# A change to a kernel

A Trainium2 kernel in Tile. Each change is traced through the code before it is run; then its result is given, and at the end why.

## The inputs

From the reference program:

~~~python
D_MODEL = 1024
BATCH = 1
SEQ = 512
DEPTH = 2
N_MIXERS = 2
N_HEADS = 16
HEAD_DIM = D_MODEL // N_HEADS
Q_BLOCK = 128
CONV_WIDTH = 3
D_FF = 4 * D_MODEL
PLE_DIM = 256
N_ATTN = (DEPTH + 1) // 2
N_CONV = DEPTH // 2
RMS_EPS = 1e-6
NEG_INF = -1e30
kernel_name = "fox_shortconv_hybrid_trunk"
_drawn_inputs = setup_inputs
def setup_inputs(seed: int = 0) -> dict:
    key = jax.random.key(seed)
    ks = jax.random.split(key, 14)
    f32 = jnp.float32
    nrm = lambda k, shape, scale: jax.random.normal(k, shape, f32) * scale
    x = jax.random.normal(ks[0], (BATCH, SEQ, D_MODEL), f32)
    p = jax.random.normal(ks[1], (DEPTH, BATCH, SEQ, PLE_DIM), f32)
    norm_g = 1.0 + nrm(ks[2], (DEPTH, 6, D_MODEL), 0.05)
    w_attn_in = nrm(ks[3], (N_ATTN, D_MODEL, 3 * D_MODEL + N_HEADS), D_MODEL ** -0.5)
    b_forget = 2.0 + nrm(ks[4], (N_ATTN, N_HEADS), 0.5)
    w_attn_out = nrm(ks[5], (N_ATTN, D_MODEL, D_MODEL), D_MODEL ** -0.5)
    w_conv_in = nrm(ks[6], (N_CONV, D_MODEL, 3 * D_MODEL), D_MODEL ** -0.5)
    conv_w = nrm(ks[7], (N_CONV, CONV_WIDTH, D_MODEL), CONV_WIDTH ** -0.5)
    w_conv_out = nrm(ks[8], (N_CONV, D_MODEL, D_MODEL), D_MODEL ** -0.5)
    w_mlp_up = nrm(ks[9], (DEPTH, D_MODEL, D_FF), D_MODEL ** -0.5)
    w_mlp_down = nrm(ks[10], (DEPTH, D_FF, D_MODEL), D_FF ** -0.5)
    w_ple_proj = nrm(ks[11], (DEPTH, PLE_DIM, D_MODEL), PLE_DIM ** -0.5)
    w_ple_gate = nrm(ks[12], (DEPTH, D_MODEL, D_MODEL), D_MODEL ** -0.5)
    return {"x": x, "p": p, "norm_g": norm_g, "w_attn_in": w_attn_in,
            "b_forget": b_forget, "w_attn_out": w_attn_out, "w_conv_in": w_conv_in,
            "conv_w": conv_w, "w_conv_out": w_conv_out, "w_mlp_up": w_mlp_up,
            "w_mlp_down": w_mlp_down, "w_ple_proj": w_ple_proj, "w_ple_gate": w_ple_gate}
def setup_inputs(seed=0):
    import zlib
    import numpy as np
    out = dict(_drawn_inputs(seed))
    spreads = {}
    factors = {}
    for name, (base, spread) in spreads.items():
        noise = np.random.default_rng([zlib.crc32(name.encode()), seed]).standard_normal(out[name].shape)
        drawn = base * np.exp(spread * noise) if base else spread * noise
        out[name] = __import__('jax').numpy.asarray(drawn.astype(out[name].dtype))
    for name, factor in factors.items():
        out[name] = (out[name] * factor).astype(out[name].dtype)
    return out
~~~

## The kernel

This version passes the check below.

~~~python
from contextlib import ExitStack
import concourse.bass as bass
import concourse.tile as tile
from concourse import mybir
from concourse._compat import with_exitstack
from concourse.masks import make_identity
F32 = mybir.dt.float32
F32R = mybir.dt.float32r
I32 = mybir.dt.int32
AF = mybir.ActivationFunctionType
ALU = mybir.AluOpType
PSUM = bass.MemoryType.PSUM
DRAM = bass.MemoryType.DRAM
P = 128
D = 1024
S = 512
H = 16
HD = 64
FF = 4096
KT = D // P
NB = S // P
UNIT = 2048
EPS = 1e-6
NEG = -1e30
MAGIC = float(0x5F3759DF)
PUT_OFF = 26000
V_CHUNKS = ((0, 384), (384, 384), (768, 272))
class Pair:
    def __init__(self, hi, lo):
        self.hi, self.lo = hi, lo
    def at(self, view):
        return Pair(view(self.hi), view(self.lo))
@with_exitstack
def trunk(ctx: ExitStack, tc, x, pT, g, wv, wqk, bf, wo, wci, cw, wco, wup, wdn, wpp, wpg, out):
    nc = tc.nc
    pool = lambda name, bufs, **k: ctx.enter_context(tc.tile_pool(name=name, bufs=bufs, **k))
    consts = pool("consts", 1)
    raws = pool("raws", 2)
    units = pool("units", 4)
    normed = pool("normed", 1)
    pages = pool("pages", 42)
    small = pool("small", 8)
    psum = pool("psum", 8, space=PSUM)
    dram = pool("dram", 1, space=DRAM)
    def page(name, dtype=F32):
        return pages.tile([P, S + 4], dtype, tag="pg", name=name)
    def bank(name):
        return psum.tile([P, S], F32, tag="ps", name=name)
    def stat(name, n=1, dtype=F32):
        return small.tile([P, n], dtype, tag=f"st{n}", name=name, bufs=32 if n == 1 else 8)
    ident = consts.tile([P, P], F32, tag="ident", name="ident")
    make_identity(nc, ident)
    order, ready, begun = [], {}, [0]
    def plan(key, src, view):
        order.append((key, src, view))
    def prepare(upto):
        while begun[0] < min(upto, len(order)):
            key, src, view = order[begun[0]]
            w = src.shape[-1]
            n = begun[0]
            begun[0] += 1
            raw = raws.tile([P, UNIT], F32, tag="raw", name=f"raw{n}")
            nc.sync.dma_start(raw[:, :w], src)
            u = units.tile([P, 2, UNIT], F32R, tag="unit", name=f"unit{n}")
            for c in (slice(0, w // 2), slice(w // 2, w)):
                split(u[:, 0, c], u[:, 1, c], raw[:, c])
            ready[key] = Pair(view(u[:, 0, :w]), view(u[:, 1, :w]))
    where = {}
    def unit(key, ahead=2):
        if not where:
            where.update({k: n for n, (k, _, _) in enumerate(order)})
        prepare(where[key] + 1 + ahead)
        return ready[key]
    cols = lambda k: (lambda t: t.rearrange("p (k c) -> p k c", k=k))
    for l in range(2):
        if l == 0:
            for c, (_, width) in enumerate(V_CHUNKS):
                for kg in range(2):
                    plan(("v", c, kg), wv[c][kg], cols(4))
            for i in range(KT):
                plan(("qk", i), wqk[i], cols(KT))
            for n in range(2):
                for kg in range(2):
                    plan(("o", n, kg), wo[2 * n + kg], cols(4))
        else:
            for i in range(0, KT, 2):
                plan(("cu", i), wci[3 * (i // 2)], cols(KT))
                plan(("b", i), wci[3 * (i // 2) + 1], cols(KT))
                plan(("cu", i + 1), wci[3 * (i // 2) + 2], cols(KT))
            for n in range(2):
                for kg in range(2):
                    plan(("co", n, kg), wco[2 * n + kg], cols(4))
        for gr in range(8):
            for j in range(2):
                plan(("up", l, 2 * gr + j), wup[16 * l + 2 * gr + j], cols(KT))
            for n in range(2):
                plan(("dn", l, gr, n), wdn[16 * l + 2 * gr + n], cols(4))
        plan(("pp", l), wpp[l], cols(2))
        for n in range(2):
            for kg in range(2):
                plan(("pg", l, n, kg), wpg[4 * l + 2 * n + kg], cols(4))
    streamed, later = [0], []
    def put_off(key, work, columns=PUT_OFF):
        later.append((streamed[0] + columns, key, work))
    def due():
        while later and later[0][0] <= streamed[0]:
            later.pop(0)[2]()
    def need(*keys):
        while any(k in keys for _, k, _ in later):
            later.pop(0)[2]()
    def mm3(ps, a, b, start, stop):
        nc.tensor.matmul(ps, a.hi, b.hi, start=start, stop=False)
        nc.tensor.matmul(ps, a.lo, b.hi, start=False, stop=False)
        nc.tensor.matmul(ps, a.hi, b.lo, start=False, stop=stop)
        streamed[0] += 3 * ps.shape[-1]
        due()
    def split(hi, lo, src):
        nc.scalar.copy(hi, src)
        nc.vector.tensor_tensor(out=lo, in0=src, in1=hi.bitcast(F32), op=ALU.subtract)
    def gain(l, i):
        ts = [page(f"g{l}_{i}_{n}") for n in range(2)]
        for n in range(2):
            nc.sync.dma_start(
                ts[n][:, :S],
                g[6 * l + i : 6 * l + i + 1, n * S : (n + 1) * S].partition_broadcast(P),
            )
        return ts
    def rstd(parts, name):
        v, t = stat(f"{name}_v"), stat(f"{name}_t")
        nc.vector.tensor_tensor(out=t, in0=parts[0], in1=parts[1], op=ALU.add)
        nc.vector.tensor_scalar(
            out=v, in0=t, scalar1=1.0 / D, scalar2=EPS, op0=ALU.mult, op1=ALU.add
        )
        i = stat(f"{name}_i", dtype=I32)
        nc.vector.tensor_scalar(
            out=i, in0=v.bitcast(I32), scalar1=1, scalar2=None, op0=ALU.logical_shift_right
        )
        yi = stat(f"{name}_yi", dtype=I32)
        nc.vector.tensor_scalar(
            out=yi, in0=i, scalar1=-1.0, scalar2=MAGIC, op0=ALU.mult, op1=ALU.add
        )
        y = yi.bitcast(F32)
        for r in range(3):
            y2, a, n = stat(f"{name}_s{r}"), stat(f"{name}_a{r}"), stat(f"{name}_y{r}")
            nc.vector.tensor_tensor(out=y2, in0=y, in1=y, op=ALU.mult)
            nc.vector.scalar_tensor_tensor(
                out=a, in0=y2, scalar=-0.5, in1=v, op0=ALU.mult, op1=ALU.mult
            )
            nc.vector.scalar_tensor_tensor(
                out=n, in0=a, scalar=1.5, in1=y, op0=ALU.add, op1=ALU.mult
            )
            y = n
        return y
    def squares(src, name):
        ss = stat(name)
        junk = page(f"{name}_j")
        nc.scalar.activation(junk[:, :S], src, AF.Square, accum_out=ss)
        return ss
    def pre_norm(t, xs, gB, hT, name, now=False):
        r = rstd([squares(xs[n][:, :S], f"{name}_q{n}_{t}") for n in range(2)], f"{name}_r{t}")
        hs = []
        for n in range(2):
            h = page(f"{name}_h{t}_{n}")
            nc.vector.scalar_tensor_tensor(
                out=h[:, :S], in0=xs[n][:, :S], scalar=r, in1=gB[n][:, :S],
                op0=ALU.mult, op1=ALU.mult,
            )
            hs.append(h)
        def turn():
            for n in range(2):
                ps = bank(f"{name}_p{t}_{n}")
                for j in range(4):
                    nc.tensor.transpose(
                        ps[:, j * P : (j + 1) * P], hs[n][:, j * P : (j + 1) * P], ident
                    )
                to = lambda h: h[:, 4 * n : 4 * n + 4, t * P : (t + 1) * P]
                split(to(hT.hi), to(hT.lo), ps.rearrange("p (j c) -> p j c", j=4))
        if now:
            turn()
        else:
            put_off(t, turn)
    def new_hT(name):
        return Pair(
            *(normed.tile([P, KT, S], F32R, tag=f"hT{s}", name=f"{name}{s}") for s in "hl")
        )
    def residual(t, ms, sums, xs, gB, name):
        r = rstd(sums, f"{name}_r{t}")
        for n in range(2):
            y = page(f"{name}_y{t}_{n}")
            nc.vector.scalar_tensor_tensor(
                out=y[:, :S], in0=ms[n], scalar=r, in1=gB[n][:, :S], op0=ALU.mult, op1=ALU.mult
            )
            nc.vector.tensor_tensor(
                out=xs[n][:, :S], in0=xs[n][:, :S], in1=y[:, :S], op=ALU.add
            )
    def load_x(name, t):
        xs = [page(f"{name}{t}_{n}") for n in range(2)]
        for n in range(2):
            nc.sync.dma_start(xs[n][:, :S], x[t * P : (t + 1) * P, n * S : (n + 1) * S])
        return xs
    def tokens(pair, k, t):
        return pair.at(lambda h: h[:, k, t * P : (t + 1) * P])
    def mixer_out(kind, lhs, xs, gB, then, opened):
        first = {}
        for n in range(2):
            ws = [unit((kind, n, kg)) for kg in range(2)]
            for t in range(NB):
                at = t in opened and n == 0
                ps = opened.pop(t) if at else bank(f"{kind}{n}_{t}")
                for k in range(KT - 1 if at else 0, KT):
                    w = ws[k // 4].at(lambda u: u[:, k % 4, :])
                    mm3(ps, lhs(k, t), w, k == 0, k == KT - 1)
                ss = squares(ps, f"{kind}s{n}_{t}")
                if n == 0:
                    m = page(f"{kind}m{t}")
                    nc.scalar.copy(m[:, :S], ps)
                    first[t] = (m[:, :S], ss)
                else:
                    m0, s0 = first.pop(t)
                    residual(t, (m0, ps), (s0, ss), xs[t], gB, f"{kind}r")
                    then(t)
    def attention(hT, start):
        tri = page("tri", F32R)
        ones = page("ones")
        nc.gpsimd.memset(ones[:, :S], 1.0)
        nc.gpsimd.affine_select(
            out=ones[:, :S], in_=ones[:, :S], compare_op=ALU.is_ge, fill=0.0, base=0,
            pattern=[[1, S]], channel_multiplier=-1,
        )
        nc.vector.tensor_copy(tri[:, :S], ones[:, :S])
        b_f = consts.tile([P, H], F32, tag="bf", name="b_f")
        vs = [units.tile([P, 2, UNIT], F32R, tag="unit", name=f"v{i}") for i in range(2)]
        logit = stat("logit", NB * H)
        for c, (c0, width) in enumerate(V_CHUNKS):
            n_v = min(width, D - c0)
            for t in range(NB):
                if c == 0:
                    start(t)
                    if t == NB - 1:
                        nc.sync.dma_start(b_f, bf[0:1, :].partition_broadcast(P))
                ws = [unit(("v", c, kg)) for kg in range(2)]
                ps = bank(f"v{c}_{t}")
                for k in range(KT):
                    w = ws[k // 4].at(lambda u: u[:, k % 4, :])
                    mm3(ps[:, :width], tokens(hT, k, t), w, k == 0, k == KT - 1)
                v = vs[t // 2][:, t % 2, :]
                i0, ni = c0 // P, n_v // P
                src = ps[:, :n_v].rearrange("p (i e d) -> p i e d", e=2, d=HD)
                block = v[:, i0 * 256 : (i0 + ni) * 256].rearrange("p (i r) -> p i r", i=ni)
                for e in range(2):
                    hi = block[:, :, 192 * e : 192 * e + HD]
                    lo = block[:, :, 64 + 64 * e : 128 + 64 * e]
                    split(hi, lo, src[:, :, e, :])
                if n_v < width:
                    nc.vector.tensor_tensor(
                        out=logit[:, t * H : (t + 1) * H], in0=ps[:, n_v:width], in1=b_f,
                        op=ALU.add,
                    )
        n_f = NB * H
        e, u, lg = stat("f_e", n_f), stat("f_u", n_f), stat("f_l", n_f)
        neg = stat("f_n", n_f)
        nc.vector.tensor_scalar(out=neg, in0=logit, scalar1=-1.0, scalar2=None, op0=ALU.mult)
        nc.vector.tensor_tensor(out=neg, in0=logit, in1=neg, op=ALU.min)
        nc.scalar.activation(e, neg, AF.Exp)
        nc.vector.tensor_scalar(out=u, in0=e, scalar1=1.0, scalar2=None, op0=ALU.add)
        nc.scalar.activation(lg, u, AF.Ln)
        rest, ru = stat("f_r", n_f), stat("f_ru", n_f)
        nc.vector.scalar_tensor_tensor(
            out=rest, in0=u, scalar=-1.0, in1=e, op0=ALU.add, op1=ALU.subtract
        )
        nc.vector.reciprocal(ru, u)
        nc.vector.tensor_tensor(out=rest, in0=rest, in1=ru, op=ALU.mult)
        nc.vector.tensor_tensor(out=lg, in0=lg, in1=rest, op=ALU.subtract)
        logf = stat("logf", n_f)
        nc.vector.scalar_tensor_tensor(
            out=logf, in0=logit, scalar=0.0, in1=lg, op0=ALU.min, op1=ALU.subtract
        )
        lf = Pair(stat("lf_h", n_f, F32R), stat("lf_l", n_f, F32R))
        split(lf.hi, lf.lo, logf)
        neg_c = dram.tile([H, S], F32, tag="neg_c", name="neg_c")
        c_q = consts.tile([P, n_f], F32, tag="c_q", name="c_q")
        c_T, neg_cT = page("c_T"), page("neg_cT")
        def sums_of_logs():
            ps_c = bank("ps_c")
            for b in range(NB):
                for half in (lf.hi, lf.lo):
                    nc.tensor.matmul(
                        ps_c[:H, b * P :], half[:, b * H : (b + 1) * H], tri[:, : S - b * P],
                        start=b == 0 and half is lf.hi, stop=b == NB - 1 and half is lf.lo,
                    )
            nc.vector.tensor_scalar(
                out=neg_cT[:H, :S], in0=ps_c[:H, :], scalar1=-1.0, scalar2=None, op0=ALU.mult
            )
            nc.sync.dma_start(neg_c, neg_cT[:H, :S])
            nc.vector.tensor_copy(c_T[:H, :S], ps_c[:H, :])
        def by_token():
            ps_q = bank("ps_q")
            for b in range(NB):
                nc.tensor.transpose(
                    ps_q[:, b * H : (b + 1) * H], c_T[:H, b * P : (b + 1) * P], ident[:H, :H]
                )
            nc.vector.tensor_copy(c_q, ps_q[:, :n_f])
        stacked, probs, outs = {}, {}, {}
        def project(i):
            w = unit(("qk", i))
            heads = [[page(f"{n}{i}_{e}", F32R) for n in ("qs", "kh", "kl")] for e in range(2)]
            stacked[i] = heads
            for s in range(2):
                ps = bank(f"qk{i}_{s}")
                for k in range(KT):
                    mm3(
                        ps, w.at(lambda u: u[:, k, s * P : (s + 1) * P]),
                        hT.at(lambda h: h[:, k, :]), k == 0, k == KT - 1,
                    )
                    if k < KT - 1:
                        yield
                for e in range(2):
                    a, b = slice(64 * e, 64 * e + 64), slice(64 - 64 * e, 128 - 64 * e)
                    q, kh, kl = heads[e]
                    if s == 0:
                        nc.scalar.mul(q[a, :S], ps[a, :], HD**-0.5)
                        nc.vector.scalar_tensor_tensor(
                            out=q[b, :S], in0=ps[a, :], scalar=HD**-0.5,
                            in1=q[a, :S].bitcast(F32), op0=ALU.mult, op1=ALU.subtract,
                        )
                    else:
                        split(kh[a, :S], kl[a, :S], ps[a, :])
                        for h in (kh, kl):
                            nc.sync.dma_start(h[b, :S].bitcast(F32), h[a, :S].bitcast(F32))
                yield
        def biases(i):
            both = page(f"pr{i}")
            for e in range(2):
                h = 2 * i + e
                long, rest = page(f"prl{h}"), page(f"prr{h}")
                places = [rest[:, 384:512], both[:, 256 * e : 256 * e + 256], rest[:, :384],
                          long[:, :S]]
                nck = page(f"nck{h}")
                nc.sync.dma_start(nck[:, :S], neg_c[h : h + 1, :].partition_broadcast(P))
                for b in range(NB):
                    n = (b + 1) * P
                    pr = places[b]
                    nc.gpsimd.tensor_tensor(
                        out=pr, in0=nck[:, :n],
                        in1=c_q[:, b * H + h : b * H + h + 1].to_broadcast([P, n]), op=ALU.add,
                    )
                    nc.gpsimd.affine_select(
                        out=pr[:, b * P : n], in_=pr[:, b * P : n], compare_op=ALU.is_ge,
                        fill=NEG, base=0, pattern=[[-1, P]], channel_multiplier=1,
                    )
                probs[h] = places
        def scores(h, b):
            q, kh, kl = stacked[h // 2][h % 2]
            n = (b + 1) * P
            nm = max(n, 256)
            pr = probs[h][b]
            ps = bank(f"sc{h}_{b}")
            qb = q[:, b * P : n]
            nc.tensor.matmul(ps[:, :nm], qb, kh[:, :nm], start=True, stop=False)
            nc.tensor.matmul(ps[:, :nm], qb, kl[:, :nm], start=False, stop=True)
            nmx, sm, rs = (stat(f"{s}{h}_{b}") for s in ("nmx", "sm", "rs"))
            nc.vector.tensor_tensor_reduce(
                out=pr, in0=ps[:, :n], in1=pr, scale=-1.0, scalar=3e38, op0=ALU.add,
                op1=ALU.min, accum_out=nmx,
            )
            nc.scalar.activation(pr, pr, AF.Exp, bias=nmx, scale=-1.0, accum_out=sm)
            nc.vector.reciprocal(rs, sm)
            nc.vector.tensor_scalar(out=pr, in0=pr, scalar1=rs, scalar2=None, op0=ALU.mult)
        turned, mixed = {}, {}
        def turn(h, j):
            ps = bank(f"pT{h}_{j}")
            for b in range(j, NB):
                nc.tensor.transpose(
                    ps[:, b * P : (b + 1) * P], probs[h][b][:, j * P : (j + 1) * P], ident
                )
            lo_q = min(j * P, S - 256)
            ph, pl = page(f"ph{h}_{j}", F32R), page(f"pl{h}_{j}", F32R)
            if lo_q < j * P:
                for z in (ph, pl):
                    nc.gpsimd.memset(z[:, lo_q : j * P].bitcast(F32), 0.0)
            split(ph[:, j * P : S], pl[:, j * P : S], ps[:, j * P :])
            turned[h, j] = (ph, pl)
        def mix(h, j):
            e = h % 2
            if j == 0:
                mixed[h] = bank(f"ps_o{h}")
                if e == 0:
                    outs[h // 2] = page(f"oT{h // 2}")
            ps_o = mixed[h]
            lo_q = min(j * P, S - 256)
            v = vs[j // 2][:, j % 2, h * P : (h + 1) * P]
            ph, pl = turned.pop((h, j))
            nc.tensor.matmul(ps_o[:, lo_q:], v, ph[:, lo_q:S], start=j == 0, stop=False)
            nc.tensor.matmul(ps_o[:, lo_q:], v, pl[:, lo_q:S], start=False, stop=j == NB - 1)
            if j == NB - 1:
                a, b = slice(64 * e, 64 * e + 64), slice(64 - 64 * e, 128 - 64 * e)
                o2 = page(f"o2{h}")
                nc.scalar.copy(o2[a, :S], ps_o[b, :])
                nc.vector.tensor_tensor(
                    out=outs[h // 2][a, :S], in0=ps_o[a, :], in1=o2[a, :S], op=ALU.add
                )
        banks_o = {}
        oT = []
        def split_o(k):
            if not oT:
                oT.append(new_hT("o"))
            split(oT[0].hi[:, k, :], oT[0].lo[:, k, :], outs.pop(k)[:, :S])
        def out_part(ts, ks):
            for k in ks:
                if k in outs:
                    split_o(k)
            ws = [unit(("o", 0, kg), ahead=0) for kg in range(2)]
            for t in ts:
                if t not in banks_o:
                    banks_o[t] = bank(f"o0_{t}")
                for k in ks:
                    w = ws[k // 4].at(lambda u: u[:, k % 4, :])
                    mm3(banks_o[t], tokens(oT[0], k, t), w, k == 0, False)
                    yield
        def steps(s):
            if s + 2 < KT:
                yield from project(s + 2)
            elif s == KT - 2:
                yield from out_part((0, 1), range(6))
            elif s == KT - 1:
                yield from out_part((2, 3), range(6))
                yield from out_part(range(4), (6,))
        for _ in project(0):
            pass
        sums_of_logs()
        LAG = 2
        n_steps = {**{s: 16 for s in range(-1, KT - 2)}, KT - 2: 12, KT - 1: 16}
        for s in range(-1, KT):
            if s == -1:
                main = project(1)
                for _ in range(8):
                    next(main)
                by_token()
                left = 8
            else:
                main, left = steps(s), n_steps[s]
            if s + 1 < KT:
                biases(s + 1)
            for c in range(8 + LAG):
                for _ in range(-(-left // max(8 - c, 1)) if c < 8 else left):
                    next(main, None)
                    left -= 1
                if s + 1 < KT and c < 8:
                    scores(2 * (s + 1) + c // 4, c % 4)
                if s >= 0 and c < 8:
                    turn(2 * s + c // 4, c % 4)
                if s >= 0 and c >= LAG:
                    mix(2 * s + (c - LAG) // 4, (c - LAG) % 4)
            for _ in main:
                pass
        split_o(KT - 1)
        return oT[0], banks_o
    def conv(hT):
        taps = consts.tile([P, KT, 3], F32, tag="taps", name="taps")
        nc.sync.dma_start(taps, cw)
        ys = []
        def project(key, s, name, lo, hi):
            w = unit(key)
            need(*range(lo // P, hi // P))
            ps = bank(name)
            for k in range(KT):
                mm3(
                    ps[:, : hi - lo], w.at(lambda u: u[:, k, s * P : (s + 1) * P]),
                    hT.at(lambda h: h[:, k, lo:hi]), k == 0, k == KT - 1,
                )
            return ps
        def gates(i, z, lo, hi):
            n = hi - lo
            c = project(("cu", i), 0, f"c{i}_{lo}", lo, hi)
            u = project(("cu", i), 1, f"u{i}_{lo}", lo, hi)
            cs = page(f"cs{i}_{lo}")
            nc.scalar.copy(cs[:, :n], c[:, :n])
            nc.vector.tensor_tensor(
                out=z[:, 2 + lo : 2 + hi], in0=u[:, :n], in1=cs[:, :n], op=ALU.mult
            )
        def finish(i, z, y, lo, hi):
            n = hi - lo
            b = project(("b", i - i % 2), i % 2, f"b{i}_{lo}", lo, hi)
            a = page(f"za{i}_{lo}")
            nc.scalar.mul(a[:, :n], z[:, 2 + lo : 2 + hi], taps[:, i, 2:3])
            for w in (1, 0):
                nc.vector.scalar_tensor_tensor(
                    out=a[:, :n], in0=z[:, w + lo : w + hi], scalar=taps[:, i, w : w + 1],
                    in1=a[:, :n], op0=ALU.mult, op1=ALU.add,
                )
            nc.vector.tensor_tensor(out=a[:, :n], in0=b[:, :n], in1=a[:, :n], op=ALU.mult)
            split(y.hi[:, lo:hi], y.lo[:, lo:hi], a[:, :n])
        for i0 in range(0, KT, 2):
            zs, both = [], []
            for i in (i0, i0 + 1):
                z = page(f"z{i}")
                nc.gpsimd.memset(z[:, 0:2], 0.0)
                zs.append(z)
                both.append(Pair(page(f"yh{i}", F32R), page(f"yl{i}", F32R)))
            for lo, hi in ((0, 256), (256, 512)) if i0 == 0 else ((0, 512),):
                gates(i0, zs[0], lo, hi)
                finish(i0, zs[0], both[0], lo, hi)
                gates(i0 + 1, zs[1], lo, hi)
                finish(i0 + 1, zs[1], both[1], lo, hi)
            ys += both
        return lambda k, t: ys[k].at(lambda h: h[:, t * P : (t + 1) * P])
    def mlp(l, hT, xs, gB, then):
        acc = {}
        def up(gr):
            hs = {}
            for lo, hi in ((0, 256), (256, 512)) if gr == 0 else ((0, 512),):
                n = hi - lo
                for f in range(4):
                    w = unit(("up", l, 2 * gr + f // 2))
                    need(*range(lo // P, hi // P))
                    ps = bank(f"up{l}_{gr}_{f}_{lo}")
                    for k in range(KT):
                        c0 = (f % 2) * P
                        mm3(
                            ps[:, :n], w.at(lambda u: u[:, k, c0 : c0 + P]),
                            hT.at(lambda h: h[:, k, lo:hi]), k == 0, k == KT - 1,
                        )
                    if f not in hs:
                        hs[f] = Pair(*(page(f"h{s}{l}_{gr}_{f}", F32R) for s in "hl"))
                    r = page(f"r{l}_{gr}_{f}_{lo}")
                    nc.scalar.activation(r[:, :n], ps[:, :n], AF.Relu)
                    nc.scalar.activation(hs[f].hi[:, lo:hi], r[:, :n], AF.Square)
                    sq = page(f"q{l}_{gr}_{f}_{lo}")
                    nc.vector.tensor_tensor(
                        out=sq[:, :n], in0=r[:, :n], in1=r[:, :n], op=ALU.mult
                    )
                    nc.vector.tensor_tensor(
                        out=hs[f].lo[:, lo:hi], in0=sq[:, :n],
                        in1=hs[f].hi[:, lo:hi].bitcast(F32), op=ALU.subtract,
                    )
            return hs
        def down(gr, hs, t, n):
            w = unit(("dn", l, gr, n))
            ps = bank(f"dn{l}_{gr}_{t}_{n}")
            for f in range(4):
                mm3(
                    ps, hs[f].at(lambda h: h[:, t * P : (t + 1) * P]),
                    w.at(lambda u: u[:, f, :]), f == 0, f == 3,
                )
            if gr == 0:
                acc[t, n] = page(f"acc{l}_{t}_{n}")
                nc.scalar.copy(acc[t, n][:, :S], ps)
            else:
                a = acc[t, n][:, :S]
                nc.vector.tensor_tensor(out=a, in0=ps, in1=a, op=ALU.add)
        for gr in range(8):
            hs = up(gr)
            if gr < 7:
                for n in range(2):
                    for t in range(NB):
                        down(gr, hs, t, n)
            else:
                for t in range(NB):
                    for n in range(2):
                        down(gr, hs, t, n)
                    fs = [acc[t, n][:, :S] for n in range(2)]
                    sums = [squares(f, f"fs{l}_{t}_{n}") for n, f in enumerate(fs)]
                    residual(t, fs, sums, xs[t], gB, f"mr{l}")
                    then(t)
    def ple(l, hT, xs, gB, then):
        ps_in = []
        for k in range(2):
            pr = Pair(page(f"pth{l}_{k}", F32R), page(f"ptl{l}_{k}", F32R))
            pt = page(f"pt{l}_{k}")
            nc.sync.dma_start(pt[:, :S], pT[l, :, k, :])
            split(pr.hi[:, :S], pr.lo[:, :S], pt[:, :S])
            ps_in.append(pr)
        wp = unit(("pp", l))
        first = {}
        for n in range(2):
            ws = [unit(("pg", l, n, kg)) for kg in range(2)]
            for t in range(NB):
                need(t)
                ps = bank(f"pg{l}_{n}_{t}")
                for k in range(KT):
                    w = ws[k // 4].at(lambda u: u[:, k % 4, :])
                    mm3(ps, tokens(hT, k, t), w, k == 0, k == KT - 1)
                gate = page(f"gate{l}_{n}_{t}")
                nc.scalar.activation(gate[:, :S], ps, AF.Sigmoid)
                pe = bank(f"pp{l}_{n}_{t}")
                for k in range(2):
                    mm3(
                        pe, ps_in[k].at(lambda h: h[:, t * P : (t + 1) * P]),
                        wp.at(lambda u: u[:, k, n * S : (n + 1) * S]), k == 0, k == 1,
                    )
                e = page(f"e{l}_{n}_{t}")
                nc.vector.tensor_tensor(out=e[:, :S], in0=pe, in1=gate[:, :S], op=ALU.mult)
                ss = squares(e[:, :S], f"es{l}_{n}_{t}")
                if n == 0:
                    first[t] = (e[:, :S], ss)
                else:
                    m0, s0 = first.pop(t)
                    residual(t, (m0, e[:, :S]), (s0, ss), xs[t], gB, f"er{l}")
                    then(t)
    first_x = {0: load_x("xa", 0)}
    g0 = gain(0, 0)
    first_x[1] = load_x("xa", 1)
    prepare(2)
    for t in (2, 3):
        first_x[t] = load_x("xa", t)
    hT = new_hT("a")
    lhs, opened = attention(
        hT, lambda t: pre_norm(t, first_x.pop(t), g0, hT, "n0", now=True)
    )
    oT = lhs
    lhs = lambda k, t: tokens(oT, k, t)
    kind = "o"
    xs = [load_x("xb", t) for t in range(NB)]
    for l in range(2):
        if l == 1:
            lhs, kind, opened = conv(hT), "co", {}
        g1, g2 = gain(l, 1), gain(l, 2)
        hT = new_hT(f"m{l}")
        mixer_out(
            kind, lhs, xs, g1, lambda t: pre_norm(t, xs[t], g2, hT, f"n2{l}"), opened
        )
        h2 = hT
        g3, g4 = gain(l, 3), gain(l, 4)
        hT = new_hT(f"p{l}")
        mlp(l, h2, xs, g3, lambda t: pre_norm(t, xs[t], g4, hT, f"n4{l}"))
        h4 = hT
        g5 = gain(l, 5)
        if l == 0:
            g0 = gain(1, 0)
            hT = new_hT("c")
            then = lambda t: pre_norm(t, xs[t], g0, hT, "n0b")
        else:
            def then(t):
                for n in range(2):
                    nc.sync.dma_start(
                        out[t * P : (t + 1) * P, n * S : (n + 1) * S], xs[t][n][:, :S]
                    )
        ple(l, h4, xs, g5, then)
def layout(x, p, norm_g, w_attn_in, b_forget, w_attn_out, w_conv_in, conv_w, w_conv_out,
           w_mlp_up, w_mlp_down, w_ple_proj, w_ple_gate):
    import numpy as np
    def tiles(w, k, c):
        K, C = w.shape
        t = w.reshape(K // (P * k), k, P, C // c, c).transpose(3, 0, 2, 1, 4)
        return t.reshape(C // c, K // (P * k), P, k * c)
    wa = np.asarray(w_attn_in)[0]
    got = {"x": np.asarray(x)[0], "g": np.asarray(norm_g).reshape(12, D)}
    got["pT"] = np.asarray(p)[:, 0].reshape(2, S, 2, P).transpose(0, 3, 2, 1)
    for c, (c0, w) in enumerate(V_CHUNKS):
        got[f"wv{c}"] = tiles(wa[:, 2 * D + c0 : 2 * D + c0 + w], 4, w)[0]
    qk = np.concatenate(
        [wa[:, :D].reshape(D, KT, P), wa[:, D : 2 * D].reshape(D, KT, P)], axis=2
    ).reshape(D, 2 * D)
    got["wqk"] = tiles(qk, KT, 256)[:, 0]
    got["bf"] = np.asarray(b_forget)
    got["wo"] = tiles(np.asarray(w_attn_out)[0], 4, 512).reshape(4, P, UNIT)
    b, c, u = (np.asarray(w_conv_in)[0].reshape(D, 3, KT // 2, 2, P)[:, s] for s in range(3))
    ci = np.stack([c[:, :, 0], u[:, :, 0], b[:, :, 0], b[:, :, 1], c[:, :, 1], u[:, :, 1]], axis=2)
    got["wci"] = tiles(ci.reshape(D, 3 * D), KT, 256)[:, 0]
    got["cw"] = np.asarray(conv_w)[0].reshape(3, KT, P).transpose(2, 1, 0)
    got["wco"] = tiles(np.asarray(w_conv_out)[0], 4, 512).reshape(4, P, UNIT)
    up, dn = np.asarray(w_mlp_up), np.asarray(w_mlp_down)
    got["wup"] = np.stack([tiles(up[l], KT, 256)[:, 0] for l in range(2)]).reshape(32, P, UNIT)
    got["wdn"] = np.stack(
        [tiles(dn[l], 4, 512).transpose(1, 0, 2, 3) for l in range(2)]
    ).reshape(32, P, UNIT)
    got["wpp"] = np.stack([tiles(np.asarray(w_ple_proj)[l], 2, D)[0, 0] for l in range(2)])
    got["wpg"] = np.stack(
        [tiles(np.asarray(w_ple_gate)[l], 4, 512) for l in range(2)]
    ).reshape(8, P, UNIT)
    return {k: np.ascontiguousarray(v) for k, v in got.items()}
def kernel(**inputs):
    import concourse.bacc as bacc
    from concourse.bass_utils import run_bass_kernel_spmd
    arrays = layout(**inputs)
    nc = bacc.Bacc("TRN2", target_bir_lowering=False, num_devices=1)
    aps = {
        n: nc.dram_tensor(f"in_{n}", a.shape, mybir.dt.from_np(a.dtype), kind="ExternalInput").ap()
        for n, a in arrays.items()
    }
    aps["wv"] = [aps.pop(f"wv{c}") for c in range(3)]
    out = nc.dram_tensor("out_0", (S, D), F32, kind="ExternalOutput").ap()
    with tile.TileContext(nc) as tc:
        trunk(tc, **aps, out=out)
    r = run_bass_kernel_spmd(nc, [{f"in_{n}": a for n, a in arrays.items()}], core_ids=[0])
    return r.results[0]["out_0"].reshape(1, S, D)
~~~

## The check

Each version is built for the chip and then run in the instruction-level simulator with its race detector on. The run must end, and the outputs must be finite and agree with the reference within bounds. A version can fail by a data race, a semaphore race, a deadlock, NaN or inf, wrong values, a read of memory that it has not written, or a refusal by the build. The simulator fills memory that was never written with NaN and refuses most reads of bytes that still belong to an earlier tile. Tile gives a tile its slot at its first write; tiles of one tag take their slots in the order in which the code first writes them, while other ready work may be reordered; a deadlock over slots is found when the kernel is built.

## Change 1, to the kernel above

~~~diff
--- before.py
+++ after.py
@@ -680,7 +680,7 @@
     }
     aps["wv"] = [aps.pop(f"wv{c}") for c in range(3)]
     out = nc.dram_tensor("out_0", (S, D), F32, kind="ExternalOutput").ap()
-    with tile.TileContext(nc) as tc:
+    with tile.TileContext(nc, linearize=True) as tc:
         trunk(tc, **aps, out=out)
     r = run_bass_kernel_spmd(nc, [{f"in_{n}": a for n, a in arrays.items()}], core_ids=[0])
     return r.results[0]["out_0"].reshape(1, S, D)
~~~

### Trace

1. The diff has one hunk, in `kernel`. `with tile.TileContext(nc) as tc:` becomes `with tile.TileContext(nc, linearize=True) as tc:`. No tile, tag, shape, bank, index or dtype changes. What it touches is the order in which the traced instructions are placed. The body behind the keyword is not printed. By its name, the instructions are kept in the order in which the code writes them, where before other ready work could be moved ahead.

2. Does a kept order break data? Every read follows its write in the code: `nc.sync.dma_start(raw[:, :w], src)` precedes `split(...)`, and `split` precedes the matmuls. A work item that was put off is traced when `due()` or `need()` runs it, so its place is the traced one. Kept order loosens no data edge, and races and wrong values get no new source.

3. What remains is slots. A tile takes its slot at its first write, and the slot comes back after all accessors of the older tile. Under a kept order, once all slots of a tag are taken, a first write can succeed only if some older tile of the tag has its last accessor earlier in the code. Each tag is tested against this.

4. `raws`, 2 slots: `raw{n}` is written and both halves are split inside the same trip of `prepare`. Raw n+2 finds raw n finished. This closes.

5. `units`, 4 slots, first trips. The main body calls `prepare(2)`, which writes unit0 (`("v",0,0)`) and unit1 (`("v",0,1)`). In `attention`, `vs = [units.tile([P, 2, UNIT], F32R, tag="unit", name=f"v{i}") for i in range(2)]` takes nothing yet, since neither tile is written there.

6. c = 0, t = 0: `start(0)` runs pre_norm with `now=True`. Then `unit(("v",0,0))` has where = 0 and ahead = 2, so `prepare(3)` writes unit2. `unit(("v",0,1))` has where = 1, so `prepare(4)` writes unit3. Tag `unit` now holds unit0, unit1, unit2 and unit3, which is 4 of 4.

7. Still t = 0: 8 `mm3` calls read unit0 (k 0..3) and unit1 (k 4..7) into `v0_0`. Then `v = vs[0][:, 0, :]` and `split(hi, lo, src[:, :, e, :])`, whose `nc.scalar.copy(hi, src)` is the first write of tile v0. It needs a fifth slot.

8. Is any of the four finished by then? unit0 and unit1 are read again by `ws[k // 4]` at t = 1, 2 and 3 of c = 0, all later in the code. unit2 and unit3 are `("v",1,0)` and `("v",1,1)`, with no matmul before c = 1. No slot has its last accessor behind this point. The need is therefore for matmuls that stand after the copy.

9. How could the previous version get through? Work at t = 1..3 does not depend on v0: each t has its own bank `v0_t`, and psum has 8. The scheduler could leave the v0 copy waiting, run the transposes, splits and matmuls of t = 1..3, release unit0 and unit1, and give these to v0 and v1. That escape is reordering around a blocked first write.

10. Could a weaker meaning of the keyword, order kept only within each engine, escape? The v0 copy is on ScalarE. The last reader of unit0 is the t = 3 matmul on TensorE, which reads `hT` columns for t = 3. Those come from `split(to(hT.hi), ...)` in `turn()`, again an `nc.scalar.copy`, traced after the v0 copy. The chain is v0 copy, unit0 release, t = 3 matmul, t = 3 scalar copy, v0 copy. The cycle stands under this reading too.

11. Middle and last places, briefly. At c = 1, `unit(("v",1,0))` calls `prepare(5)`, so unit4 is first written before the c = 1 matmuls that finish unit2 and unit3, while v0 and v1 are live: full again. In the last PLE, n = 1, `unit(("pg",1,1,1))` can prepare nothing beyond the end of `order`, so that place is quiet.

12. PSUM before step 7: `n0_p0_0`, `n0_p0_1` and `v0_0` take 3 of 8 banks. Pages: two each for x of four blocks, two gains, and the few of pre_norm, plus `tri` and `ones`, stay far below 42. Neither tag stalls earlier, so the unit tag is met first.

13. Finding: with the order kept, the first write of v0 waits for slots that only later instructions release. This is independent of timing and values and arises during slot allocation when the kernel is built. The unprinted body of `linearize` is the only reservation; a meaning that still reordered across engines and within each engine would let it pass. The forecast is a deadlock over the `unit` slots, found by the build.

Verdict before the run: it deadlocks (chance of passing: 7 in 100).

### Result

The version deadlocked.

~~~text
DeadlockException: Deadlock detected!
Tile v0_125 (needed by I-217, InstTensorCopy from kernel.py::118) is waiting for a slot of tag 'unit' of pool 'units' (bufs=4); all of that tag's slots are held by unit0_97, unit1_104, unit2_180, unit3_187.
If the tiles on a line above must be live at the same time, raise bufs= for their tag or give some of them another tag.
  line 683, in kernel: with tile.TileContext(nc, linearize=True) as tc:
~~~

## Trying a fix

Steps 6 and 7 found it: v0_125, wanted by I-217, meets unit0_97 to unit3_187 in all 4 slots. Prefetch must leave room for v0 and v1. The same slip sits in conv and ple, and PUT_OFF lets turn write hT before its predecessor's last reads.

~~~diff
--- before.py
+++ after.py
@@ -24,5 +24,5 @@
 NEG = -1e30
 MAGIC = float(0x5F3759DF)
-PUT_OFF = 26000
+PUT_OFF = 46080
 V_CHUNKS = ((0, 384), (384, 384), (768, 272))
 class Pair:
@@ -67,5 +67,5 @@
             ready[key] = Pair(view(u[:, 0, :w]), view(u[:, 1, :w]))
     where = {}
-    def unit(key, ahead=2):
+    def unit(key, ahead=1):
         if not where:
             where.update({k: n for n, (k, _, _) in enumerate(order)})
@@ -239,5 +239,5 @@
                     if t == NB - 1:
                         nc.sync.dma_start(b_f, bf[0:1, :].partition_broadcast(P))
-                ws = [unit(("v", c, kg)) for kg in range(2)]
+                ws = [unit(("v", c, kg), ahead=0) for kg in range(2)]
                 ps = bank(f"v{c}_{t}")
                 for k in range(KT):
~~~

The v phase then holds two weight units plus v0 and v1; each project holds two plus those; ple and the first conv pair peak at four. The last ple block's old hT reads end 43008 columns after the first put-off, below 46080, and need() still forces each turn before its reader. Pages recount to at most about 36 of 42, and no space is added. The remaining risk is a miscounted slot or what linearize does unseen. Chance of passing: 85 in 100.

The patched version passed the check.

The run confirms that the three hunks together let the linearized kernel build and pass; it was not run on a chip. No run tested a hunk alone, so the stalls in `conv`, `ple` and `hT` rest on the recount. The patch cures the fault for the check and keeps `linearize=True`. It gives up prefetch depth, one unit fewer by default and none in the v phase, and puts the norms' turns off longer.

## Why change 1 failed

The deciding rule comes from Tile's slot allocation and the message: a first write needs a free slot of its tag, and a slot is freed only after its tile's last accessor. With the order kept, that accessor has to stand earlier in the code.

Before the change the scheduler could leave the v0 copy waiting and run the transposes, `hT` splits and matmuls of t = 1 to 3, which free unit0 and unit1.

On a chip. The build stops while the instructions are being ordered, so no program exists and nothing reaches a chip.

The trace in hindsight. Steps 5 to 9 decided it. One phrase of step 9 is too wide: not all work at t = 1..3 is independent of v0, since the value split of t = 1 also writes v0 and those of t = 2 and 3 write v1. The transposes, `hT` splits and matmuls that the step then lists are independent, so its conclusion holds.

Step 1 reads the meaning of `linearize` from its name, since its body is not printed. The deadlock bears out that the keyword removes the reordering that let the first version through, but not whether it orders across engines or only within each; step 10 shows that the cycle stands either way.

Step 11 looks at n = 1 of the last PLE, where nothing is left to prepare. By the count, the tight place is n = 0: with `ahead=2` the `pp` unit and four `pg` units ask for five slots. Neither that nor the second stall of step 11, unit4 at c = 1, was shown by a run, because the first build stops at v0 and the patched version has the shorter prefetch. Step 11 also passes over `project(0)`, where `ahead=2` asks for qk units 0, 1 and 2 beside the live v0 and v1, again five slots. Step 3 sets out to test each tag, yet no step counts `hTh` and `hTl`, each with one slot. In `mixer_out` a turn put off by 26000 columns comes before the old tile's reads end, 36864 columns on.

To carry over. When a change fixes a Tile kernel's instruction order, walk each tag in code order and check that every first write finds a slot that is still unused or whose last accessor already stands earlier. Prefetched tiles that share a tag with long-lived ones, as `unit` does here, are the place to count first; tags with one slot, written by work that is put off, come next.
